# A change to a kernel

A Trainium2 kernel in raw Bass. Each change is traced through the code before it is run; then its result is given, and at the end why.

## The inputs

From the reference program:

~~~python
D_MODEL = 1024
BATCH = 1
SEQ = 256
DEPTH = 2
F32 = jnp.float32
EPS = 1e-6
MEM_LEN = 256
MAX_POS_OFFSET = 1024
SSM_WIDTH = 512
SSM_GROUP = 16
SSM_GROUPS = SSM_WIDTH // SSM_GROUP
SSM_STATE = 64
DT_MIN = 1e-3
DT_MAX = 1e-1
ATT_HEAD_DIM = 64
ATT_SLOTS = 4
DIL_PAIRS = ((128, 1), (512, 4), (2048, 16))
N_DIL = len(DIL_PAIRS)
ATT_HEADS = ATT_SLOTS * N_DIL
ATT_WIDTH = ATT_HEADS * ATT_HEAD_DIM
ATT_OUT = ATT_SLOTS * ATT_HEAD_DIM
BLOCK = 128
ROPE_THETA = 10000.0
X_HEADS = 4
X_HEAD_DIM = 128
X_WIDTH = X_HEADS * X_HEAD_DIM
N_BRANCH = 3
IN_COLS = SSM_WIDTH + 3 * ATT_WIDTH + X_WIDTH + N_BRANCH * D_MODEL
D_FF = 2816
N_EXPERTS = 8
TOP_K = 2
D_FF_EXPERT = 3584
N_DENSE = (DEPTH + 1) // 2
N_MOE = DEPTH // 2
kernel_name = 'hybrid_s5_dilated_memory_moe_block'
~~~

The reference program's inputs, by name, type and shape:

~~~text
x: float32 [1, 256, 1024]
mem: float32 [1, 256, 1024]
positions: int32 [1, 256]
norm_mix: float32 [2, 1024]
w_in: float32 [2, 1024, 6400]
ssm_a_re: float32 [2, 32, 64]
ssm_a_im: float32 [2, 32, 64]
ssm_log_dt: float32 [2, 32]
ssm_b_re: float32 [2, 32, 64, 16]
ssm_b_im: float32 [2, 32, 64, 16]
ssm_c_re: float32 [2, 32, 16, 64]
ssm_c_im: float32 [2, 32, 16, 64]
ssm_d: float32 [2, 512]
ssm_w_glu: float32 [2, 512, 1024]
w_ssm_out: float32 [2, 512, 1024]
att_q_norm: float32 [2, 64]
att_k_norm: float32 [2, 64]
w_att_out: float32 [2, 256, 1024]
norm_mem: float32 [2, 1024]
w_mem_kv: float32 [2, 1024, 1024]
mem_q_norm: float32 [2, 128]
mem_k_norm: float32 [2, 128]
w_mem_out: float32 [2, 512, 1024]
w_o: float32 [2, 1024, 1024]
norm_ffn: float32 [2, 1024]
ffn_w_gate: float32 [1, 1024, 2816]
ffn_w_up: float32 [1, 1024, 2816]
ffn_w_down: float32 [1, 2816, 1024]
moe_w_router: float32 [1, 1024, 8]
moe_w_gate: float32 [1, 8, 1024, 3584]
moe_w_up: float32 [1, 8, 1024, 3584]
moe_w_down: float32 [1, 8, 3584, 1024]
~~~

## The kernel

This version passes the check below. Parts that the changes do not touch are left out, as marked.

~~~python
import math
from contextlib import ExitStack
import numpy as np
import concourse.bass as bass
from concourse import mybir
F32 = mybir.dt.float32
F32R = mybir.dt.float32r
I32 = mybir.dt.int32
ALU = mybir.AluOpType
ACT = mybir.ActivationFunctionType
AX = mybir.AxisListType
P = 128
BANK = 512
# ... lines 14 to 21 left out
def decoder_trunk(nc, x_in, mem_in, positions, norm_mix, w_in, a_re, a_im, log_dt, b_re, b_im,
# ... lines 23 to 25 left out
    _, SEQ, D = x_in.shape
    MEM = mem_in.shape[1]
    L = norm_mix.shape[0]
    C = SEQ // P
    KD = D // P
    COLS = w_in.shape[2]
    GROUPS, STATE = a_re.shape[1:]
# ... lines 33 to 43 left out
    XD = g_mq.shape[1]
# ... lines 45 to 47 left out
    FF = ffn_gate.shape[2]
    NE = router.shape[2]
    FE = moe_gate.shape[3]
    assert SEQ == MEM == 2 * P and 2 * STATE == P and L == 2 and HD == 64 and XD == P
    TILE = 2048
    KT = TILE // BANK
    R = 3
# ... lines 55 to 58 left out
    NF = FF // 256
    FFN_TILES = 3 * NF
# ... lines 61 to 66 left out
    def sem(name):
        if name not in sems:
            sems[name] = ctx.enter_context(nc.semaphore(name))
        return sems[name]
    def buffers(stack):
        return lambda name, shape, dt=F32: stack.enter_context(nc.sbuf_tensor(name, shape, dt))
    with ctx:
        sb = buffers(ctx)
        ps = ctx.enter_context(nc.psum_tensor("ps", [P, 8, BANK], F32))
        x = sb("x", [P, C, D])
        h = sb("h", [P, C, D])
        def renamed(name, shape, dt):
            with ExitStack() as place:
                return place.enter_context(nc.sbuf_tensor(name, shape, dt))
# ... lines 81 to 86 left out
        ring = sb("ring", [P, R, TILE])
        ident = sb("ident", [P, P])
        ones = sb("ones", [P, P])
        before = sb("before", [P, P])
# ... lines 91 to 99 left out
        rs = sb("rs", [P, 4])
# ... lines 101 to 139 left out
        first = ExitStack()
        sb1 = buffers(first)
# ... lines 142 to 146 left out
        first.close()
# ... lines 148 to 167 left out
        gate_act = fb("gate_act", [P, BANK])
        act_out = fb("act_out", [P, BANK])
        dense_only = ExitStack()
        hT_hi = buffers(dense_only)("hT_hi", [P, KD, SEQ], F32R)
        hT_lo = buffers(dense_only)("hT_lo", [P, KD, SEQ], F32R)
# ... lines 173 to 185 left out
        gate = fb("gate", [P, C, NE])
# ... lines 187 to 190 left out
        def flat(t):
            names = "abcd"[:len(t.shape) - 1]
            return t[:].rearrange(f"p {' '.join(names)} -> p ({' '.join(names)})")
        def spread(a, axis, n):
            a = a.unsqueeze(axis)
            shape = list(a.shape)
            shape[axis] = n
            return a.to_broadcast(shape)
# ... lines 199 to 212 left out
        omT = (xT_hi[:, KT:KT + XH], xT_lo[:, KT:KT + XH])
# ... lines 214 to 222 left out
        def blocks(w, k0, k1, n0, n1):
            return w[k0 * P:k1 * P, n0:n1].rearrange("(k p) n -> p k n", p=P)
        def mix_tiles(l):
            t = [blocks(w_mem_kv[l], KT * i, KT * i + KT, BANK * n, BANK * n + BANK)
                 for n in range(2) for i in range(2)]
            t += [blocks(w_in[l], KT * i, KT * i + KT, BANK * n, BANK * n + BANK)
                  for n in range(IN_FULL - 1) for i in range(2)]
            t += [blocks(w_glu[l], 0, KT, BANK * n, BANK * n + BANK) for n in (1, 0)]
            t += [blocks(w_in[l], KT * i, KT * i + KT, BANK * n, BANK * n + BANK)
                  for n in range(IN_FULL - 1, IN_FULL) for i in range(2)]
            t += [blocks(w_in[l], 0, KD, IN_FULL * BANK, COLS)]
            t += [blocks(w_ssm_out[l], 0, KT, BANK * n, BANK * n + BANK) for n in range(2)]
            t += [blocks(w_att_out[l], 0, 2, 0, D)]
            t += [blocks(w_mem_out[l], 0, KT, BANK * n, BANK * n + BANK) for n in range(2)]
            t += [blocks(w_o[l], KT * i, KT * i + KT, BANK * n, BANK * n + BANK)
                  for i in range(2) for n in range(2)]
# ... lines 239 to 244 stand in the diff
            pairs_ = ("middle", "column")
            for kind in (*pairs_ * 2, *pairs_ * (IN_FULL - 1), "column", "column", *pairs_, "column", "transposes",
                         "column", "column", "two columns", "column", "column", "middle", "middle", "column", "column"):
                if kind == "middle":
                    mid += 1
                    uses.append(("middle_tiles_used", mid))
                else:
                    col += 2 if kind == "two columns" else 1
                    if kind != "transposes":
# ... lines 254 to 275 left out
        VALUE_COL = 2 + (IN_FULL - 1) + 2
        SOUT_COL = VALUE_COL + 3
# ... lines 278 to 292 left out
        BASE = [0, MIX_TILES + FFN_TILES]
# ... lines 294 to 299 left out
            queue.dma_start(dt16[:], log_dt[l].rearrange("(j g) -> j g", g=2)).then_inc(rates, 16)
        def load_matrices(queue, l):
            s = lparams[l]
            for r, w in enumerate((b_re, b_im)):
                queue.dma_start(b_raw[:, r], w[l].rearrange("(j g) p c -> (g p) j c", g=2)).then_inc(s, 16)
            for r, w in enumerate((c_re, c_im)):
                for half in range(2):
                    queue.dma_start(c_raw[:, r, :, half * STATE:(half + 1) * STATE],
# ... lines 308 to 314 stand in the diff
                        sp.wait_ge(sem("lo_ready"), i - MIX_TILES + 1 + R * shift)
# ... lines 316 to 323 stand in the diff
                    sem("par_loaded"), 16)
            o = 3 * L * KD
            for g, n in ((ssm_d, L * KS), (g_mq, L), (g_mk, L)):
                sp.dma_start(par_rows[o:o + n, :], g.rearrange("l (k p) -> (l k) p", p=P)).then_inc(sem("par_loaded"), 16)
                o += n
            for i in range(2):
                load(i, mix_tiles(0)[i])
            load_rates(nc.sync, 0)
            sp.dma_start(x[:], x_in[0].rearrange("(c p) d -> p c d", p=P)).then_inc(sem("x_loaded"), 16)
            load(2, mix_tiles(0)[2])
            sp.dma_start(pos_i[:], positions.rearrange("o (c p) -> p (o c)", p=P)).then_inc(sem("pos_loaded"), 16)
            load_matrices(nc.sync, 0)
            for l in range(L):
                sp.dma_start(gqk[:, l, 0, :], g_q[l:l + 1, :].to_broadcast([P, HD])).then_inc(params, 16)
                sp.dma_start(gqk[:, l, 1, :], g_k[l:l + 1, :].to_broadcast([P, HD])).then_inc(params, 16)
            for l in range(L):
                for i, src in enumerate(mix_tiles(l)):
                    if l > 0 or i >= R:
# ... lines 342 to 359 stand in the diff
            sp.wait_ge(sem("slot_used"), L * (UNITS + 2))
            sp.wait_ge(sem("probsT_ready"), L * UNITS)
            def load_e(c, src, turn, first=False):
                if not first:
                    sp.wait_ge(sem("lo_ready"), FFN_TILES + RM * (turn - 1) + c % RM + 1)
                v = ring_e[:, c % RM, :].rearrange("p (k n) -> p k n", n=src.shape[2])
                sp.dma_start(v, src).then_inc(full_e[c % RM], 16)
            def moe_src(e, f, i):
                w = (moe_gate, moe_gate, moe_up, moe_up)[i]
                src = w[0].rearrange("e k n -> (e k) n")[
                    bass.ds(e * D + (i % 2) * KT * P, KT * P), bass.ds(f * BANK, BANK)]
                return src.rearrange("(k p) n -> p k n", p=P)
            def moe_down_src(e, f, i):
                src = moe_down[0].rearrange("e k n -> (e k) n")[
                    bass.ds(e * FE + f * BANK + i * 2 * P, 2 * P), :]
                return src.rearrange("(k p) n -> p k n", p=P)
            def expert_loads(e, turn0, first):
                for i in range(4):
                    load_e(i, moe_src(e, 0, i), turn0, first)
                for i in range(2):
                    load_e(4 + i, moe_src(e, 1, i), turn0, first)
# ... lines 381 to 384 left out
                with sp.Fori(2, NFE) as f:
# ... lines 386 to 394 left out
            with sp.Fori(1, NE) as e:
                expert_loads(e, NFE * e, False)
            sp.wait_ge(sem("routed"), 1)
            busiest = sp.value_load(most[0:1, 0:1])
            with sp.If(busiest > P):
                with sp.Fori(0, NE) as e:
                    expert_loads(e, NFE * NE + NFE * e, False)
            sp.wait_ge(sem("x_final"), 1)
            sp.dma_start(out[0].rearrange("(c p) d -> p c d", p=P), x[:]).then_inc(sem("stored"), 16)
            sp.wait_ge(sem("stored"), 16)
        @block.gpsimd
        def _(pool):
# ... lines 407 to 430 left out
            def rsqrt_mean(dst, src, count, of, done):
                pool.wait_ge(*of)
                chain(nc.gpsimd.tensor_scalar(src, src, 1.0 / count, EPS, ALU.mult, ALU.add))
                nc.gpsimd.tensor_tensor(dst, src, half_neg[:, 0:src.shape[1]], ALU.pow).then_inc(done, 1)
            rsqrt_mean(rs[:, 0:C], ss[:, 0:C], D, (sem("mem_squared"), 1), sem("mem_rs"))
            for l in range(L):
                rsqrt_mean(rs[:, 2:2 + C], ss[:, 2:2 + C], D, (sem("x_squared"), 2 * l + 1), sem("x_rs"))
# ... lines 438 to 448 left out
                rsqrt_mean(rs[:, 2:2 + C], ss[:, 2:2 + C], D, (sem("x_squared"), 2 * l + 2), sem("x_rs"))
        @block.tensor
        def _(pe):
            tr = [0]
            used = [0]
            def batch(ins, wait=None):
# ... lines 455 to 459 left out
                for a in ins:
                    o = ps[0:a.shape[1], 4 + tr[0] % 4, col:col + a.shape[0]]
                    last = nc.tensor.transpose(o, a, ident[0:a.shape[0], 0:a.shape[0]])
# ... lines 463 to 465 left out
            def tile(n, width=BANK):
                pe.wait_ge(full[n % R], 16 * (n // R + 1))
                return ring[:, n % R, :].rearrange("p (k n) -> p k n", n=width)
            def split_product(o, x_hi, x_lo, w_hi, w_lo, first, end):
                nc.tensor.matmul(o, x_hi, w_hi, start=first, stop=False, skip_group_check=True)
                nc.tensor.matmul(o, x_hi, w_lo, start=False, stop=False, skip_group_check=True)
                return nc.tensor.matmul(o, x_lo, w_hi, start=False, stop=end, skip_group_check=True)
# ... lines 473 to 480 left out
            def part(n, i, tiles, lhs, k_tile, width=BANK, between=None):
                pair = 2 * (acc[0] % 2)
# ... lines 483 to 485 left out
                if split:
                    w_hi, w_lo = split_weights(n + i, width)
                else:
                    w = tile(n + i, width)
                for c in range(C):
                    for k in range(k_tile):
                        kk = i * k_tile + k
                        o, t = ps[:, pair + c, 0:width], slice(c * P, (c + 1) * P)
                        first, end = kk == 0, kk == tiles * k_tile - 1
# ... lines 495 to 510 left out
            def out_half_part(n, i, half, between=None):
                if i == 0:
                    pe.wait_ge(sem("columns_used"), acc[0] + half - 1)
                pair = 2 * ((acc[0] + half) % 2)
                w_hi, w_lo = split_weights(n + 2 * i + half)
                for c in range(C):
                    for k in range(KT):
                        kk, t = i * KT + k, slice(c * P, (c + 1) * P)
# ... lines 519 to 523 left out
            def block_pairs(src, k0, k1, wait):
                for k in range(k0, k1, 2):
                    batch([src[:, c, (k + i) * P:(k + i + 1) * P] for i in range(2) for c in range(C)], wait)
            def mixer(l):
# ... lines 528 to 549 left out
                block_pairs(x, 0, KD, (sem("x_loaded"), 16) if l == 0 else (sem("x_ready"), 1))
# ... lines 551 to 604 left out
                def scores(u):
# ... lines 606 to 613 left out
                    for g in range(NG):
                        hd = g * SLOTS + s
                        o = HD * (hd % 2)
                        bank, col = 4 + g * nk // BANK, g * nk % BANK
                        last = nc.tensor.matmul(ps[:, bank, col:col + nk], qkT[o:o + HD, 0, hd // 2, c * P:(c + 1) * P],
# ... lines 619 to 626 left out
                def weigh_values(u):
                    nb = blocks_of(u)
                    for b in range(nb):
                        if u >= ATT_UNITS:
                            hd, kc = (u - ATT_UNITS) % 2 * 2 + b // 2, b % 2
                            o, v = 2 * P + b // 2 * XD, kv[:, kc, XW + hd * XD:XW + (hd + 1) * XD]
                            first, end = kc == 0, kc == 1
                        else:
# ... lines 635 to 638 left out
                            first, end = b == 0, b == nb - 1
                        last = nc.tensor.matmul(ps[:, 5, o:o + v.shape[1]], pT[:, b * P:(b + 1) * P], v,
                                                start=first, stop=end, skip_group_check=True)
                    return last
                for s in range(UNITS + 2):
# ... lines 644 to 656 left out
                    if s < len(FILL):
# ... lines 658 to 662 left out
                        elif t == "transposes":
                            pe.wait_ge(sem("glu_done"), l + 1)
                            pe.wait_ge(sem("columns_used"), acc[0] - 1)
                            pair = 2 * (acc[0] % 2)
                            for q in range(KS):
                                for c in range(C):
                                    col = (q % 2 * C + c) * P
                                    last = nc.tensor.transpose(ps[:, pair + q // 2, col:col + P],
# ... lines 671 to 677 left out
                        else:
                            part(n_in + 2 * t + (2 if t == IN_FULL - 1 else 0), i, 2, xT, KT)
# ... lines 680 to 688 left out
                w_hi, w_lo = split_weights(n + 2, D)
                for half in range(2):
                    pair = 2 * (acc[0] % 2)
                    pe.wait_ge(sem("columns_used"), acc[0] - 1)
                    o = slice(half * BANK, (half + 1) * BANK)
                    for c in range(C):
                        for k in range(2):
                            t = slice(c * P, (c + 1) * P)
                            last = split_product(ps[:, pair + c, :], oT[0][:, k, t], oT[1][:, k, t], w_hi[:, k, o],
                                                 w_lo[:, k, o], k == 0, k == 1)
# ... lines 699 to 702 left out
                part(n + 4, 0, 1, omT, KS, between=lambda: block_pairs(merged, 0, KT, (sem("merged_ready"), 2 * l + 1)))
# ... lines 704 to 706 left out
                block_pairs(merged, KT, KD, (sem("merged_ready"), 2 * l + 2))
                out_half_part(n, 0, 1)
                pe.wait_ge(sem("transposed_used"), batches_to(l, "merged"))
                out_half_part(n, 1, 0)
                out_half_part(n, 1, 1, between=lambda: block_pairs(x, 0, KT, (sem("x_half_ready"), l + 1)))
                acc[0] += 2
            def split_tile(m, width, shift=0):
                pe.wait_ge(sem("lo_ready"), m + 1 + shift)
# ... lines 715 to 727 stand in the diff
                    for j in range(2):
                        for c in range(C):
                            last = nc.tensor.transpose(ps[:, 2, j * SEQ + c * P:j * SEQ + (c + 1) * P],
                                                       act_out[:, c * 256 + j * P:c * 256 + (j + 1) * P], ident[:])
                    last.then_inc(sem("actT_done"), 1)
                def down(f, m, shift, first, end, between=None, lhs=(aT_hi, aT_lo)):
                    pe.wait_ge(sem("actT_ready"), f)
                    w_hi, w_lo = split_tile(m, D, shift)
                    for c in range(C):
                        for half in range(2):
                            for j in range(2):
                                t = slice(j * SEQ + c * P, j * SEQ + (c + 1) * P)
                                last = split_product(ps[:, 4 + 2 * c + half, :], lhs[0][:, t], lhs[1][:, t],
                                                     w_hi[:, j, half * BANK:(half + 1) * BANK],
                                                     w_lo[:, j, half * BANK:(half + 1) * BANK],
                                                     first and j == 0, end and j == 1)
                        if c == 0 and between is not None:
# ... lines 745 to 771 stand in the diff
                step(NF - 1, 3 * (NF - 2), False, NF)
                down(NF, FFN_TILES - 1, 0, False, True, lhs=(end_hi, end_lo))
            def experts():
                block_pairs(x, KT, KD, (sem("x_mixed"), 2))
                pe.wait_ge(sem("router_loaded"), 16)
                for half in range(2):
                    pe.wait_ge(sem("transposed_used"), batches_to(1, "ffn") - 2 + 2 * half)
                    for c in range(C):
                        for k in range(half * KT, (half + 1) * KT):
# ... lines 781 to 799 left out
                def hidden(bank, m, shift):
                    for i in range(2):
                        w_hi, w_lo = split_tile(m + i, BANK, shift)
                        for k in range(KT):
                            kk = i * KT + k
                            last = split_product(ps[:, bank, :], xe_hi[:, kk, :], xe_lo[:, kk, :], w_hi[:, k, :],
                                                 w_lo[:, k, :], kk == 0, kk == KD - 1)
                        if i == 0:
                            last.then_inc(sem("split_used"), 1)
                    last.then_inc(sem("split_used"), 1)
                def act_transposes(a):
                    pe.wait_ge(sem("act_ready"), a)
                    for j in range(4):
                        last = nc.tensor.transpose(ps[:, 2, j * P:(j + 1) * P], act_out[:, j * P:(j + 1) * P], ident[:])
                    last.then_inc(sem("actT_done"), 1)
                def down(a, m, shift, first, end, between=None, lhs=(aT_hi, aT_lo)):
                    pe.wait_ge(sem("actT_ready"), a)
                    for i in range(2):
                        w_hi, w_lo = split_tile(m + i, D, shift)
                        for half in range(2):
                            for j in range(2):
                                t = slice((2 * i + j) * P, (2 * i + j + 1) * P)
                                last = split_product(ps[:, 4 + half, :], lhs[0][:, t], lhs[1][:, t],
                                                     w_hi[:, j, half * BANK:(half + 1) * BANK],
                                                     w_lo[:, j, half * BANK:(half + 1) * BANK],
                                                     first and i == 0 and j == 0, end and i == 1 and j == 1)
                        if i == 0:
                            last.then_inc(sem("split_used"), 1)
                            if between is not None:
                                act_transposes(between)
                    last.then_inc(sem("split_used"), 1)
                def gate_first(e, gathers):
                    pe.wait_ge(sem("xe_ready"), gathers)
                    pe.wait_ge(sem("silu_done"), NF + NFE * e)
                    hidden(0, FFN_TILES, MOE_TILES * e)
                def expert(e, gathers, last_one):
                    a0 = NF + NFE * e
                    s0 = MOE_TILES * e
                    M = FFN_TILES
                    pe.wait_ge(sem("act_ready"), a0)
                    hidden(1, M + 2, s0)
# ... lines 841 to 844 left out
                    def step(f, shift, first, between=None):
                        pe.wait_ge(sem("silu_done"), a0 + f)
                        hidden(0, M + 4, shift)
                        act_transposes(a0 + f)
                        if first and not last_one:
                            gather(gathers + 1)
                        hidden(1, M + 6, shift)
                        down(a0 + f, M + 8, shift, first, False, between)
                    step(1, s0, True)
                    with pe.Fori(2, NFE - 1) as f:
                        step(f, s0 + 6 * (f - 1), False)
                    step(NFE - 1, s0 + 6 * (NFE - 2), False, a0 + NFE)
# ... lines 857 to 861 left out
                    for c in range(C):
                        t = slice(c * P, (c + 1) * P)
                        for half in range(2):
                            o = ps[:, ADD_BANKS[2 * c + half], :]
                            d = slice(half * BANK, (half + 1) * BANK)
# ... lines 867 to 869 left out
                def one_pass(base, gathers):
                    gather(gathers + 1)
                    gate_first(base, gathers + 1)
                    with pe.Fori(0, NE - 1) as e:
# ... lines 874 to 886 left out
        def _(act):
# ... lines 888 to 902 left out
            def weights_high(l, count=1):
                for _ in range(count):
# ... lines 905 to 908 left out
                    act.wait_ge(full[n % R], 16 * (n // R + 1))
                    if m - l * len(SPLIT) >= 2:
                        act.wait_ge(*mixer_use(l, SPLIT[m - l * len(SPLIT) - 2]))
                    nc.scalar.activation(hi_m[:, (m + 1) % 2, :], ring[:, n % R, :], ACT.Copy).then_inc(
                        sem("mixer_hi_ready"), 1)
            def take_columns(dst):
                act.wait_ge(sem("columns_done"), cols[0] + 1)
                pair = 2 * (cols[0] % 2)
                for c in range(C):
                    last = nc.scalar.activation(dst[:, c, :], ps[:, pair + c, 0:dst.shape[2]], ACT.Copy,
                                                scale=rs[:, 2 + c:3 + c])
# ... lines 920 to 926 left out
            def mixer(l):
# ... lines 928 to 930 left out
                if l == 0:
# ... lines 932 to 934 left out
                    for q in range(0, KD, 2):
# ... lines 936 to 939 left out
                        for i in range(2):
                            last = nc.scalar.activation(xT_hi[:, q + i, :], b[:, i * SEQ:(i + 1) * SEQ], ACT.Copy,
                                                        scale=gains[:, 1, 0, q + i:q + i + 1])
# ... lines 943 to 1004 left out
                def head_squares(src, o, dim, heads, sums, scrap):
                    act.wait_ge(sem("columns_used"), cols[0])
                    for c in range(C):
                        for hd in range(heads):
                            last = nc.scalar.activation(scrap(c, hd), src[:, c, o + hd * dim:o + (hd + 1) * dim],
                                                        ACT.Square, accum_out=sums(c, hd))
                    return last
                for n in range(2, SSM_COLS + 1):
# ... lines 1013 to 1025 left out
                    for i, (src, o) in enumerate(((z, MQ0), (kv, 0))):
                        if n == SQUARES_AT[2 + i]:
                            last = head_squares(src, o, XD, XH, lambda c, hd: rm[:, i, c, hd:hd + 1],
# ... lines 1029 to 1041 left out
                for s in range(UNITS + 2):
# ... lines 1043 to 1047 left out
                    if s < ATT_UNITS:
                        w = NG * (s // SLOTS + 1) * P
                        act.wait_ge(sem("max_ready"), UNITS * l + s + 1)
                        nc.scalar.activation(pr[:, s % 2, 0:w], sc[:, s % 2, 0:w], ACT.Exp, scale=-1.0,
                                             bias=stat[:, s, 0:1], accum_out=stat[:, s, 1:2]).then_inc(
                                                 sem("probs_ready"), 1)
                    elif s < UNITS:
                        c, hd = (s - ATT_UNITS) // 2, (s - ATT_UNITS) % 2 * 2
                        act.wait_ge(sem("max_ready"), UNITS * l + s + 1)
                        for i in range(2):
                            last = nc.scalar.activation(
                                pr[:, s % 2, i * MEM:(i + 1) * MEM], ps[:, 4, i * MEM:(i + 1) * MEM], ACT.Exp,
                                scale=XD ** -0.5, bias=rm[:, 0, c, hd + i:hd + i + 1],
# ... lines 1061 to 1064 left out
                    if s < len(FILL):
                        t, i = FILL[s]
                        if t == "glu":
                            if i == 0:
                                act.wait_ge(sem("columns_done"), cols[0] + 1)
                                act.wait_ge(sem("columns_used"), cols[0])
                                pair = 2 * (cols[0] % 2)
                                nc.scalar.activation(sig, ps[:, pair:pair + 2, :], ACT.Sigmoid).then_inc(
# ... lines 1073 to 1078 left out
                        elif t == "transposes":
                            act.wait_ge(sem("columns_done"), cols[0] + 1)
                            pair = 2 * (cols[0] % 2)
                            nc.scalar.activation(flat(soT_hi), flat_banks(pair, 2), ACT.Copy).then_inc(
# ... lines 1083 to 1102 left out
                for q in range(0, XH, 2):
                    operand_high(omT[0], q)
                weights_high(l, 3)
                for q in range(0, KT, 2):
                    operand_high(xT_hi, q)
                weights_high(l)
                for q in range(KT, KD, 2):
                    operand_high(xT_hi, q)
                weights_high(l, 2)
# ... lines 1112 to 1129 stand in the diff
                        for i in range(2):
                            last = nc.scalar.activation(hT_hi[:, q + i, :], b[:, i * SEQ:(i + 1) * SEQ], ACT.Copy,
                                                        scale=gains[:, 2, 0, q + i:q + i + 1])
                        last.then_inc(sem("hT_hi_ready"), 1)
# ... lines 1134 to 1171 stand in the diff
                    act.wait_ge(sem("split_used"), FFN_TILES - 2 + i)
                    weights_high(1)
            def experts():
                def split(c, M, s, turn):
                    hi_part(ring_e[:, c % RM, :], (full_e[c % RM], 16 * (turn + 1)), M, s)
                for q in range(0, KT, 2):
                    from_batch(pairs(hT, q, lambda k: gains[:, 2, 1, k:k + 1]))
                act.wait_ge(sem("columns_done"), COL_TILES * L)
                split(0, FFN_TILES, 0, 0)
                for q in range(KT, KD, 2):
                    from_batch(pairs(hT, q, lambda k: gains[:, 2, 1, k:k + 1]))
                act.wait_ge(sem("x_mixed"), L)
                sum_squares(2, x, "x_squared")
                split(1, FFN_TILES + 1, 0, 0)
                act.wait_ge(sem("logits_ready"), 1)
                act.wait_ge(sem("x_rs"), 2 * L)
                for c in range(C):
                    last = nc.scalar.activation(lg[:, c, :], lg[:, c, :], ACT.Exp, scale=rs[:, 2 + c:3 + c])
                last.then_inc(sem("routes_exp"), 1)
                split(2, FFN_TILES + 2, 0, 0)
# ... lines 1192 to 1194 left out
                def expert(e, gathers, last_one):
                    a0 = NF + NFE * e
                    t0 = NFE * e
                    s0 = MOE_TILES * e
                    M = FFN_TILES
                    def silu(a, gate_done):
                        act.wait_ge(sem("split_used"), gate_done)
                        act.wait_ge(sem("act_ready"), a)
                        nc.scalar.activation(gate_act[:], ps[:, 0, :], ACT.Silu).then_inc(sem("silu_done"), 1)
                    def act_hi(a, down_done, dst=aT_hi):
                        act.wait_ge(sem("actT_done"), a)
                        act.wait_ge(sem("split_used"), down_done)
                        nc.scalar.activation(dst[:, 0:BANK], ps[:, 2, :], ACT.Copy).then_inc(sem("aT_hi_ready"), 1)
                    split(3, M + 3, s0, t0)
                    silu(a0, M + s0 + 2)
                    def step(f, s, turn):
                        for i in range(4):
                            split(4 + i, M + 4 + i, s, turn + (4 + i) // RM)
                        act_hi(a0 + f, M + s + 4)
                        split(8, M + 8, s, turn + 1)
                        silu(a0 + f, M + s + 6)
                        split(9, M + 9, s, turn + 1)
                    with act.Fori(1, NFE) as f:
                        step(f, s0 + 6 * (f - 1), t0 + f - 1)
                    split(4, M + MOE_TILES - 2, s0, t0 + NFE - 1)
                    act_hi(a0 + NFE, M + s0 + 1, last_hi)
                    split(5, M + MOE_TILES - 1, s0, t0 + NFE - 1)
                    if not last_one:
                        act.wait_ge(sem("split_used"), M + s0 + MOE_TILES - 4)
# ... lines 1224 to 1228 left out
                    act.wait_ge(sem("split_used"), M + s0 + MOE_TILES)
# ... lines 1230 to 1232 left out
                def one_pass(base, gathers):
                    if base:
                        for i in range(3):
                            split(i, FFN_TILES + i, MOE_TILES * base, NFE * base)
                    gathered_high(gathers + 1)
                    with act.Fori(0, NE - 1) as e:
# ... lines 1239 to 1250 left out
        def _(dve):
# ... lines 1252 to 1324 left out
            def ssm_setup(l):
# ... lines 1326 to 1368 left out
                for r, (p, q, op) in enumerate(((f_re, f_im, ALU.subtract), (f_im, f_re, ALU.add))):
                    V.tensor_tensor(b_tmp, b_raw[:, 0], p, ALU.mult)
                    chain(V.tensor_tensor(b_tmp2, b_raw[:, 1], q, ALU.mult))
                    for g in range(2):
                        rows = slice(g * STATE, (g + 1) * STATE)
# ... lines 1374 to 1478 left out
            def attention(l):
# ... lines 1480 to 1492 left out
                for s in range(UNITS + 2):
# ... lines 1494 to 1523 left out
                    if s == GLU_AT + 2:
                        dve.wait_ge(sem("columns_used"), COL_TILES * l + VALUE_COL - 1)
                        dve.wait_ge(sem("columns_done"), COL_TILES * l + VALUE_COL)
                        pair = 2 * ((VALUE_COL - 1) % 2)
                        V.tensor_tensor(sout, ps[:, pair:pair + 2, :], sig, ALU.mult).then_inc(sem("columns_used"), 1)
                        dve.wait_ge(sem("columns_used"), COL_TILES * l + VALUE_COL)
                        V.memset(stat[:, 0, 3:4], 0.0).then_inc(sem("glu_done"), 1)
                    if s >= 1 and FILL[s - 1][0] == "transposes":
                        dve.wait_ge(sem("soT_hi_ready"), l + 1)
                        pair = 2 * ((SOUT_COL - 1) % 2)
                        V.tensor_tensor(flat(soT_lo), ps[:, pair:pair + 2, :].rearrange("p b n -> p (b n)"),
# ... lines 1535 to 1538 left out
            def gated(b, half):
                dve.wait_ge(sem("columns_done"), cols[0] + 1)
                pair = 2 * (cols[0] % 2)
                g = gate_of(b, half)
                dst = merged[:, :, half * BANK:(half + 1) * BANK] if b == 0 else g
                V.tensor_tensor(dst, ps[:, pair:pair + 2, :], g, ALU.mult).then_inc(sem("columns_used"), 1)
                cols[0] += 1
            def add_branch(b, half):
                o = slice(half * BANK, (half + 1) * BANK)
# ... lines 1548 to 1553 left out
            def residual(l, half):
                dve.wait_ge(sem("columns_done"), cols[0] + 1)
                pair = 2 * (cols[0] % 2)
                o = slice(half * BANK, (half + 1) * BANK)
                cols[0] += 1
                V.tensor_tensor(x[:, :, o], ps[:, pair:pair + 2, :], x[:, :, o], ALU.add).then_inc(
                    sem("columns_used"), 1)
                dve.wait_ge(sem("columns_used"), cols[0])
                V.memset(mark[:], 0.0).then_inc(sem("x_mixed" if half else "x_half_ready"), 1)
            def merge(l):
# ... lines 1564 to 1579 left out
                operand_low(xT, 0, KT, batches_to(l, "mem_out"))
# ... lines 1581 to 1584 left out
                operand_low(xT, KT, KD, batches_to(l, "mem_out"))
                weights_low(l, 2)
                residual(l, 0)
            def lo_part(src, m, shift):
                dve.wait_ge(sem("hi_ready"), m + 1 + shift)
                last = V.tensor_tensor(lo[:, m % H, :], src, hi[:, m % H, :].bitcast(F32), ALU.subtract)
                last.then_inc(sem("lo_ready"), 1)
            def act_low(a, hi_=aT_hi, lo_=aT_lo):
                dve.wait_ge(sem("aT_hi_ready"), a)
                V.tensor_tensor(lo_[:, 0:BANK], ps[:, 2, :], hi_[:, 0:BANK].bitcast(F32), ALU.subtract).then_inc(
                    sem("actT_ready"), 1)
            def act_product(a, up_done):
                dve.wait_ge(sem("split_used"), up_done)
                dve.wait_ge(sem("silu_done"), a)
                V.tensor_tensor(act_out[:], ps[:, 1, :], gate_act[:], ALU.mult).then_inc(sem("act_ready"), 1)
            def dense():
                def split(m, shift):
                    n_ = MIX_TILES + m
                    lo_part(ring[:, n_ % R, :], m, 3 * shift)
                for half in range(2):
                    if half == 1:
                        residual(0, 1)
                    split(half, 0)
                    for q in range(half * KT, (half + 1) * KT, 2):
                        dve.wait_ge(sem("hT_hi_ready"), q // 2 + 1)
                        for i in range(2):
                            b = ps[:, 4 + (batches_to(0, "merged") + q // 2) % 4, i * SEQ:(i + 1) * SEQ]
                            last = V.scalar_tensor_tensor(out=hT_lo[:, q + i, :], in0=b,
                                                          scalar=gains[:, 2, 0, q + i:q + i + 1],
# ... lines 1614 to 1644 stand in the diff
                dve.wait_ge(sem("split_used"), FFN_TILES)
                for c in range(C):
                    last = V.tensor_tensor(x[:, c, :], ps[:, 4 + 2 * c:6 + 2 * c, :].rearrange("p b n -> p (b n)"),
                                           x[:, c, :], ALU.add)
                last.then_inc(sem("x_ready"), 1)
                dve.wait_ge(sem("x_ready"), 1)
            def route():
                for c in range(1):
                    V.memset(slot_of[:], -1.0)
# ... lines 1654 to 1658 left out
                lo_part(ring_e[:, 0, :], FFN_TILES, 0)
# ... lines 1660 to 1686 left out
            def route_weights():
                dve.wait_ge(sem("routes_exp"), 1)
                chain(V.tensor_tensor(gate[:], lg[:], sel[:], ALU.mult))
                chain(V.tensor_reduce(rstat[:, 2:4], gate[:], AX.X, ALU.add))
                chain(V.reciprocal(rstat[:, 2:4], rstat[:, 2:4]))
                chain(V.tensor_tensor(gate[:], gate[:], spread(rstat[:, 2:4], 2, NE), ALU.mult))
                lo_part(ring_e[:, 1, :], FFN_TILES + 1, 0)
            def experts():
                route()
                def dispatch(e):
                    for c in range(C):
                        last = V.tensor_scalar(disp[:, c, :], ramp[:, 0:P], slot_of[:, c, bass.ds(e, 1)], None,
# ... lines 1699 to 1708 left out
                def split(c, M, s):
                    lo_part(ring_e[:, c % RM, :], M, s)
                def add_rows(e_here, e):
                    dve.wait_ge(sem("added"), 4 * e + 1)
                    for c in range(C):
                        for half in range(2):
                            i = 2 * c + half
                            o = slice(half * BANK, (half + 1) * BANK)
                            dve.wait_ge(sem("combined"), 4 * e + i + 1)
                            V.scalar_tensor_tensor(x[:, c, o], ps[:, ADD_BANKS[i], :],
                                                   gate[:, c, bass.ds(e_here, 1)], x[:, c, o], ALU.mult,
                                                   ALU.add).then_inc(sem("added"), 1)
                def expert(e_here, e, gathers, first_one, last_one):
                    a0 = NF + NFE * e
                    s0 = MOE_TILES * e
                    M = FFN_TILES
# ... lines 1725 to 1735 left out
                    def step(f, s, first=False):
                        for i in range(2 if first else 0, 4):
                            split(4 + i, M + 4 + i, s)
                        act_low(a0 + f)
                        split(8, M + 8, s)
                        if first and not last_one:
                            scale_gathered(gathers + 1)
                        split(9, M + 9, s)
                        act_product(a0 + f + 1, M + s + 8)
                    step(1, s0, True)
                    with dve.Fori(2, NFE) as f:
# ... lines 1747 to 1800 left out
def kernel(**inputs):
# ... lines 1802 to 1811 left out
    shape = inputs["x"].shape
# ... lines 1813 to 1816 left out
~~~

## The check

Each version is built for the chip and then run in the instruction-level simulator with its race detector on. The run must end, and the outputs must be finite and agree with the reference within bounds. A version can fail by a data race, a semaphore race, a deadlock, NaN or inf, wrong values, a read of memory that it has not written, or a refusal by the build. The simulator fills memory that was never written with NaN and refuses most reads of bytes that still belong to an earlier tile.

## Change 1, to the kernel above

~~~diff
--- before.py
+++ after.py
@@ -239,6 +239,7 @@
             assert len(t) == MIX_TILES
             return t
         full = [sem(f"tile_arrived_{r}") for r in range(R)]
+        up_full = [sem(f"up_columns_arrived_{r}") for r in range(R)]
         COL_TILES = 2 + IN_FULL + 1 + 2 + 1 + 3 * 2 + 2
         def tile_uses():
             uses, col, mid = [], 0, 0
@@ -308,7 +309,7 @@
                                    w[l].rearrange("(q g) c p -> (g c) q p", q=4)).then_inc(s, 16)
         @block.sync
         def _(sp):
-            def load(n, src, shift=0):
+            def load(n, src, shift=0, blocks_=None, cols_=slice(None)):
                 if n >= R:
                     i = n - R if n < BASE[1] + R else n - R - BASE[1]
                     if MIX_TILES <= i and n < BASE[1] + R:
@@ -316,8 +317,9 @@
                     else:
                         name, count = USES[i]
                         sp.wait_ge(sem(name), count + (0 if n < BASE[1] + R else {"columns_done": COL_TILES}.get(name, MIDDLE)))
-                v = ring[:, n % R, :].rearrange("p (k n) -> p k n", n=src.shape[2])
-                sp.dma_start(v, src).then_inc(full[n % R], 16)
+                v = ring[:, n % R, :].rearrange("p (k n) -> p k n", k=blocks_ or src.shape[1])
+                sp.dma_start(v[:, :, cols_], src).then_inc(full[n % R], 16)
+                return v
             sp.dma_start(h[:], mem_in[0].rearrange("(c p) d -> p c d", p=P)).then_inc(sem("mem_loaded"), 16)
             for i, g in enumerate((norm_mix, norm_mem, norm_ffn)):
                 sp.dma_start(par_rows[i * L * KD:(i + 1) * L * KD, :], g.rearrange("l (k p) -> (l k) p", p=P)).then_inc(
@@ -342,18 +344,22 @@
                         load(BASE[l] + i, src)
                 if l == 0:
                     n0 = MIX_TILES
-                    def gate_tile(w, f):
-                        return w[0][:, bass.ds(f * 256, 256)].rearrange("(k p) n -> p k n", p=P)
+                    def load_pair(n, f, half, shift=0):
+                        rows = slice(half * KT * P, (half + 1) * KT * P)
+                        gate, up = (w[0][rows, bass.ds(f * 256, 256)].rearrange("(k p) n -> p k n", p=P)
+                                    for w in (ffn_gate, ffn_up))
+                        v = load(n, gate, shift, KT, slice(0, 256))
+                        sp.dma_start(v[:, :, 256:BANK], up).then_inc(up_full[n % R], 16)
                     def down_tile(f):
                         return ffn_down[0][bass.ds(f * 256, 256), :].rearrange("(k p) n -> p k n", p=P)
-                    load(n0, gate_tile(ffn_gate, 0))
-                    load(n0 + 1, gate_tile(ffn_up, 0))
-                    load(n0 + 2, gate_tile(ffn_gate, 1))
-                    load(n0 + 3, gate_tile(ffn_up, 1))
+                    load_pair(n0, 0, 0)
+                    load_pair(n0 + 1, 0, 1)
+                    load_pair(n0 + 2, 1, 0)
+                    load_pair(n0 + 3, 1, 1)
                     load(n0 + 4, down_tile(0))
                     with sp.Fori(2, NF) as f:
-                        load(n0 + 5, gate_tile(ffn_gate, f), f - 2)
-                        load(n0 + 6, gate_tile(ffn_up, f), f - 2)
+                        load_pair(n0 + 5, f, 0, f - 2)
+                        load_pair(n0 + 6, f, 1, f - 2)
                         load(n0 + 7, down_tile(f - 1), f - 2)
                     load(n0 + 3 * NF - 1, down_tile(NF - 1))
             sp.dma_start(rt[:], router[0].rearrange("(k p) e -> p k e", p=P)).then_inc(sem("router_loaded"), 16)
@@ -715,13 +721,15 @@
                 return (hi[:, m % H, :].rearrange("p (k n) -> p k n", n=width),
                         lo[:, m % H, :].rearrange("p (k n) -> p k n", n=width))
             def dense():
-                def hidden(bank, m, shift):
-                    w_hi, w_lo = split_tile(m, 256, shift)
+                def hidden(m, half, shift=0, between=None):
+                    w_hi, w_lo = split_tile(m, BANK, shift)
                     for c in range(C):
-                        for k in range(KD):
-                            last = split_product(ps[:, bank, c * 256:(c + 1) * 256], hT_hi[:, k, c * P:(c + 1) * P],
-                                                 hT_lo[:, k, c * P:(c + 1) * P], w_hi[:, k, :], w_lo[:, k, :],
-                                                 k == 0, k == KD - 1)
+                        for k in range(KT):
+                            kk, tt = half * KT + k, slice(c * P, (c + 1) * P)
+                            last = split_product(ps[:, c, :], hT_hi[:, kk, tt], hT_lo[:, kk, tt], w_hi[:, k, :],
+                                                 w_lo[:, k, :], kk == 0, kk == KD - 1)
+                        if c == 0 and between is not None:
+                            between()
                     last.then_inc(sem("split_used"), 1)
                 def act_transposes(f):
                     pe.wait_ge(sem("act_ready"), f)
@@ -745,27 +753,14 @@
                             act_transposes(between)
                     last.then_inc(sem("split_used"), 1)
                 def step(f, shift, first, between=None):
-                    pe.wait_ge(sem("silu_done"), f)
-                    hidden(0, 2, shift)
                     act_transposes(f)
-                    hidden(1, 3, shift)
+                    hidden(2, 0, shift)
+                    hidden(3, 1, shift)
                     down(f, 4, shift, first, False, between)
-                def hidden_half(bank, m, half):
-                    w_hi, w_lo = split_tile(m, 256)
-                    for c in range(C):
-                        for k in range(half * KT, (half + 1) * KT):
-                            last = split_product(ps[:, bank + c, 0:256], hT_hi[:, k, c * P:(c + 1) * P],
-                                                 hT_lo[:, k, c * P:(c + 1) * P], w_hi[:, k, :], w_lo[:, k, :],
-                                                 k == 0, k == KD - 1)
-                    if half == 1:
-                        last.then_inc(sem("split_used"), 1)
                 pe.wait_ge(sem("transposed_used"), batches_to(0, "ffn") - 2)
-                hidden_half(0, 0, 0)
-                block_pairs(x, KT, KD, (sem("x_mixed"), 1))
-                hidden_half(2, 1, 0)
+                hidden(0, 0, between=lambda: block_pairs(x, KT, KD, (sem("x_mixed"), 1)))
                 pe.wait_ge(sem("transposed_used"), batches_to(0, "ffn"))
-                hidden_half(0, 0, 1)
-                hidden_half(2, 1, 1)
+                hidden(1, 1)
                 step(1, 0, True)
                 with pe.Fori(2, NF - 1) as f:
                     step(f, 3 * (f - 1), False)
@@ -1112,18 +1107,21 @@
                 cols[0] += 8
             def flat_banks(b, n):
                 return ps[:, b:b + n, :].rearrange("p b n -> p (b n)")
-            def hi_part(src, src_full, m, shift, after=True):
+            def hi_part(src, src_full, m, shift, after=True, up=None):
                 act.wait_ge(*src_full)
+                if up is not None:
+                    act.wait_ge(*up)
                 if after:
                     act.wait_ge(sem("split_used"), m - H + 1 + shift)
                 nc.scalar.activation(hi[:, m % H, :], src, ACT.Copy).then_inc(sem("hi_ready"), 1)
             def dense():
-                def split(m, shift, after=True):
+                def split(m, shift, after=True, pair=None):
                     n = MIX_TILES + m
-                    hi_part(ring[:, n % R, :], (full[n % R], 16 * (n // R + 1 + shift)), m, 3 * shift, after)
+                    up = None if pair is None else (up_full[n % R], 16 * pair)
+                    hi_part(ring[:, n % R, :], (full[n % R], 16 * (n // R + 1 + shift)), m, 3 * shift, after, up)
                 for half in range(2):
                     act.wait_ge(sem("columns_done"), COL_TILES - 1 + half)
-                    split(half, 0, False)
+                    split(half, 0, False, 1)
                     for q in range(half * KT, (half + 1) * KT, 2):
                         act.wait_ge(sem("transposed"), emptied[0] + 1)
                         b = ps[:, 4 + emptied[0] % 4, :]
@@ -1134,38 +1132,39 @@
                         emptied[0] += 1
                 act.wait_ge(sem("x_mixed"), 1)
                 sum_squares(2, x, "x_squared")
-                def silu(gate_done, first=False):
+                def silu(gate_done):
                     act.wait_ge(sem("split_used"), gate_done)
                     for c in range(C):
                         o = slice(c * 256, (c + 1) * 256)
-                        last = nc.scalar.activation(gate_act[:, o], ps[:, c, 0:256] if first else ps[:, 0, o], ACT.Silu,
-                                                    scale=rs[:, 2 + c:3 + c])
+                        last = nc.scalar.activation(gate_act[:, o], ps[:, c, 0:256], ACT.Silu, scale=rs[:, 2 + c:3 + c])
                     last.then_inc(sem("silu_done"), 1)
                 def act_hi(f, dst=aT_hi):
                     act.wait_ge(sem("actT_done"), f)
                     nc.scalar.activation(dst[:, 0:BANK], ps[:, 2, :], ACT.Copy).then_inc(sem("aT_hi_ready"), 1)
                 def step(f, s, wait_act):
-                    split(2, s)
-                    split(3, s)
                     if wait_act:
                         act.wait_ge(sem("split_used"), 3 * f - 1)
                     act_hi(f)
                     split(4, s)
+                    split(5, s, pair=f + 1)
                     act.wait_ge(sem("act_ready"), f)
-                    silu(3 * f)
-                split(2, 0, False)
+                    silu(3 * f + 1)
+                    split(6, s, pair=f + 2)
+                split(2, 0, False, 1)
                 act.wait_ge(sem("x_rs"), 2)
-                silu(1, True)
-                split(3, 0)
-                act_hi(1)
-                split(4, 0)
-                act.wait_ge(sem("act_ready"), 1)
-                silu(3)
+                silu(2)
+                split(3, 0, pair=2)
+                step(1, 0, False)
                 for k in range(KD):
                     last = nc.scalar.activation(xT_hi[:, k, :], memT[:, k, :], ACT.Copy, scale=gains[:, 1, 1, k:k + 1])
                 last.then_inc(sem("memory_hi_ready"), 1)
-                with act.Fori(2, NF) as f:
+                with act.Fori(2, NF - 1) as f:
                     step(f, f - 1, True)
+                act.wait_ge(sem("split_used"), 3 * NF - 4)
+                act_hi(NF - 1)
+                split(FFN_TILES - 2, 0)
+                act.wait_ge(sem("act_ready"), NF - 1)
+                silu(3 * NF - 2)
                 split(FFN_TILES - 1, 0)
                 act_hi(NF, end_hi)
                 for i in range(2):
@@ -1614,31 +1613,35 @@
                                                           in1=hT_hi[:, q + i, :].bitcast(F32), op0=ALU.mult,
                                                           op1=ALU.subtract)
                         last.then_inc(sem("transposed_used"), 1)
-                def dense_product(a, up_done, first=False):
+                def dense_product(a, up_done):
                     dve.wait_ge(sem("split_used"), up_done)
                     dve.wait_ge(sem("silu_done"), a)
                     for c in range(C):
                         o = slice(c * 256, (c + 1) * 256)
-                        last = V.scalar_tensor_tensor(out=act_out[:, o], in0=ps[:, 2 + c, 0:256] if first else ps[:, 1, o],
+                        last = V.scalar_tensor_tensor(out=act_out[:, o], in0=ps[:, c, 256:BANK],
                                                       scalar=rs[:, 2 + c:3 + c],
                                                       in1=gate_act[:, o], op0=ALU.mult, op1=ALU.mult)
                     last.then_inc(sem("act_ready"), 1)
                 split(2, 0)
                 dve.wait_ge(sem("x_rs"), 2)
-                dense_product(1, 2, True)
+                dense_product(1, 2)
+                split(3, 0)
                 def step(f, s):
-                    split(3, s)
                     act_low(f)
                     split(4, s)
+                    split(5, s)
                     dense_product(f + 1, 3 * f + 1)
+                    split(6, s)
                 step(1, 0)
                 dve.wait_ge(sem("memory_hi_ready"), 1)
                 for q in range(0, KD, 2):
                     last = memory_low(1, q)
                 last.then_inc(sem("memT_scaled"), 1)
-                with dve.Fori(2, NF) as f:
-                    split(2, f - 1)
+                with dve.Fori(2, NF - 1) as f:
                     step(f, f - 1)
+                act_low(NF - 1)
+                split(FFN_TILES - 2, 0)
+                dense_product(NF, 3 * NF - 2)
                 split(FFN_TILES - 1, 0)
                 act_low(NF, end_hi, end_lo)
                 weights_low(1, 2)
~~~

### Trace

1. Hunks in order.
   - `up_full`: three new semaphores, one per ring slot.
   - `load`: the view is now sized by `k=`, gets a column slice, and returns `v`.
   - sync FFN loads: `load_pair` fills a slot with a half of K (4 blocks), gate in columns 0:256 and up in 256:512. The two DMAs signal `full` and `up_full`.
   - PE: `hidden(m, half)` writes `ps[:, c, :]` (banks 0 and 1, 512 wide). `step` loses its `silu_done` wait and puts the transposes first. `hidden_half` goes away.
   - ACT: `hi_part` gains the wait `up`. Splits are reordered, the loop stops at NF-1 and a tail is peeled.
   - DVE: `dense_product` reads `ps[:, c, 256:BANK]`; splits reordered, tail peeled.

2. Constants: SEQ 256, C=2, KD=8, KT=4, R=3, FF=2816, so NF=11 and FFN_TILES=33. H is set in an unseen line. `hi[:, m % H, :]` is indexed with static m while the shift moves by 3, which fits H=3, and so does `split(2, ..., False)` without a release wait. H=3 is used below.

3. Does the new view alter the other tiles? The slot has 2048 elements. Mixer tiles are 4x512, the last `w_in` piece is 8x(6400-6144)=8x256, `w_att_out` is 2x1024, and down tiles are 2x1024. Every k·n is 2048, so `k=src.shape[1]` gives the same n. For pairs, k=4 gives n=512, and the two slices 0:256 and 256:512 fill the slot. The row slice 0:512 or 512:1024 is inside D, and f=10 ends at column 2816. No part of the slot stays unwritten.

4. Can the up DMA overwrite a slot still in use? From tile 3 on it follows `load` on the sync stream, after `sp.wait_ge(sem("lo_ready"), i - MIX_TILES + 1 + R * shift)`; tiles 0 to 2 wait in `load` for the use of the mixer tile in their slot. For m=5, f=2 that is 3, so tile 2 has been split by both ACT and DVE. For m=29, f=10, it is 27. The wait covers both DMAs.

5. Counts of `up_full`. Slots by m mod 3: residue 0 receives m=0,3,6,...,30; residue 1 only m=1; residue 2 receives m=2,5,...,29. ACT waits:
   - m=0,1,2: pair 1, right.
   - m=3: pair 2, second arrival on residue 0, right.
   - `split(5, s, pair=f + 1)` at f=1 is m=5, second on residue 2; at f=9 it is m=29, tenth, pair 10.
   - `split(6, s, pair=f + 2)` at f=1 is m=6, third; at f=9 it is m=30, eleventh, pair 11.
   
   Two DMAs on one of these semaphores are never in flight together: the later load needs `lo_ready` of the earlier tile, and that tile's hi split has waited for both arrivals. The Trainium skill's DMA page warns of early completions that fill a shared count; separate `full` and `up_full` semaphores avoid that here. Layer 1's `full` counts are untouched by up arrivals, still one increment of 16 per tile.

6. PE order: tiles 0, 1, then `step(f)` takes 3f-1, 3f, 3f+1. At f=10 that is 29, 30, 31, then `down(NF, 32)`. The loads agree: m=4 is down(0), m=7 down(1), m=31 down(9), m=32 down(10). Each adds one to `split_used`, so tile m leaves m+1.

7. Accumulation: bank c opens at kk==0 in the half-0 tile and is resumed by the half-1 tile. Does some other start fall in the bank between? c=0 uses bank 0 and c=1 bank 1; the `between` transposes go to banks 4 to 7. The skill's PSUM page limits a `first_mm` clear to its own bank, so the partial sums survive. Output is 512 fp32, exactly one bank.

8. Is the removed `silu_done` wait needed? Banks 0 and 1 are read by ACT's silu f and DVE's product f. `act_transposes(f)` waits `act_ready` >= f, and that product waited `silu_done` >= f. Both reads therefore finish before `hidden(2)` opens. ACT and DVE now share a bank, gate half and up half, which would be a collision if simultaneous. `dve.wait_ge(sem("silu_done"), a)` comes before the product, and that increment is on silu's last activation. PE is past the bank by `split_used` 3f+1. No two engines meet.

9. First use of banks 0 and 1: COL_TILES=26, so out-halves 24 and 25 use pairs 0 and 2. PE reached `block_pairs(x, 0, KT, x_half_ready)`, which follows residual(0,0)'s read of pair 0. Bank 2 is first written by `act_transposes(1)`, after `act_ready` 1, which DVE signals after residual(0,1). Bank 2 is rewritten only after act_low(f), since product f+1 follows it on DVE's FIFO, and `down(f)` also waited `actT_ready` f. Closed.

10. hT: `hidden(0, 0)` reads kk 0..3 after batches-2, and `hidden(1, 1)` reads 4..7 after the full `transposed_used`. `last` in `hidden(0)` is reassigned by c=1, so the release follows the final read.

11. Start-up for deadlock. ACT: splits 0, 1, then batches that PE produces in `between`, which needs only lo of tile 0 and residual(0,1). Then split(2), silu(2) on tiles 0 and 1 done, split(3) needing `split_used` 1 and a load released by lo 0. DVE: split(2), product 1, split(3). PE transposes 1, runs tiles 2 and 3. ACT act_hi(1), split(4) (needs 2), split(5) (needs 3, tile 2 done), silu(4) (tile 3 done), split(6) (needs 4). DVE matches in the order act_low, 4, 5, product(2,4), 6. PE's down needs lo 5 and `actT_ready` 1, both earlier. No cycle.

12. Middle f=5: ACT waits 14 (down tile 13 done) before overwriting aT_hi; splits 16, 17, 18; silu waits 16, tile 15. PE needs lo 16 for tile 15, made by split(6) at f=4. Loads of 17 and 18 need lo 15 and 16, already present.

13. Tail: the loops end at f=9 with split 30. ACT then waits 29 = 3·10-1, act_hi(10), split(31), silu(31) on tile 30, split(32), act_hi(11). DVE: act_low(10), split 31, product(11, 31), split 32, act_low(11). PE in down(10) waits `act_ready` 11, whose chain needs only `split_used` 31. Totals: hi_ready 33, silu_done 1+9+1=11, act_ready 11. The experts' base NF still holds, and layer 1's waits 31 and 32 keep the same tile meaning.

14. gate_act is rewritten by silu f+1 after `act_ready` f; act_out by product f+1 after act_low(f), which implies the transposes finished. In the product only one tensor input is in PSUM, a legal form. Whether three more semaphores fit cannot be counted from printed lines; 256 exist.

15. Weighing: no fault was met. The riskiest new access is the shared bank between gate and up with the dropped PE wait; `pe.wait_ge(sem("act_ready"), f)` together with DVE's `silu_done` wait closes it. What remains is the unseen H and semaphore total. The forecast is a pass.

Verdict before the run: it passes the check (chance of passing: 92 in 100).

### Result

The version passed the check. It also gave the right result on a Trainium2 chip.

## Why change 1 passed

A near version failed with a semaphore race:

~~~text
SemaphoreRace: SP (I-159) increments semaphore 120:up_half_arrived_0 from 16 to 32 and is not ordered after Activation (I-5898)'s wait for it >= 16, which can be met by SP (I-153) (incremented it to 16) and also by this update: on hardware the wait may pass after either.
~~~

From that version to this one:

~~~diff
--- before.py
+++ after.py
@@ -240,4 +240,5 @@
             return t
         full = [sem(f"tile_arrived_{r}") for r in range(R)]
+        up_full = [sem(f"up_columns_arrived_{r}") for r in range(R)]
         COL_TILES = 2 + IN_FULL + 1 + 2 + 1 + 3 * 2 + 2
         def tile_uses():
@@ -349,5 +350,5 @@
                                     for w in (ffn_gate, ffn_up))
                         v = load(n, gate, shift, KT, slice(0, 256))
-                        sp.dma_start(v[:, :, 256:BANK], up).then_inc(sem(f"up_half_arrived_{half}"), 16)
+                        sp.dma_start(v[:, :, 256:BANK], up).then_inc(up_full[n % R], 16)
                     def down_tile(f):
                         return ffn_down[0][bass.ds(f * 256, 256), :].rearrange("(k p) n -> p k n", p=P)
@@ -1117,9 +1118,9 @@
                 def split(m, shift, after=True, pair=None):
                     n = MIX_TILES + m
-                    up = None if pair is None else (sem(f"up_half_arrived_{pair[1]}"), 16 * (pair[0] + 1))
+                    up = None if pair is None else (up_full[n % R], 16 * pair)
                     hi_part(ring[:, n % R, :], (full[n % R], 16 * (n // R + 1 + shift)), m, 3 * shift, after, up)
                 for half in range(2):
                     act.wait_ge(sem("columns_done"), COL_TILES - 1 + half)
-                    split(half, 0, False, (0, half))
+                    split(half, 0, False, 1)
                     for q in range(half * KT, (half + 1) * KT, 2):
                         act.wait_ge(sem("transposed"), emptied[0] + 1)
@@ -1146,12 +1147,12 @@
                     act_hi(f)
                     split(4, s)
-                    split(5, s, pair=(f + 1, 0))
+                    split(5, s, pair=f + 1)
                     act.wait_ge(sem("act_ready"), f)
                     silu(3 * f + 1)
-                    split(6, s, pair=(f + 1, 1))
-                split(2, 0, False, (1, 0))
+                    split(6, s, pair=f + 2)
+                split(2, 0, False, 1)
                 act.wait_ge(sem("x_rs"), 2)
                 silu(2)
-                split(3, 0, pair=(1, 1))
+                split(3, 0, pair=2)
                 step(1, 0, False)
                 for k in range(KD):
~~~

The place most likely to break is the extra arrival count for the up columns. `sp.dma_start(v[:, :, 256:BANK], up).then_inc(up_full[n % R], 16)` gives each ring slot its own count. The second arrival on a slot comes from the tile three later, and `load` first waits `sp.wait_ge(sem("lo_ready"), i - MIX_TILES + 1 + R * shift)`. That value follows DVE's split, which waits `hi_ready`, which follows ACT's `act.wait_ge(*up)` for the earlier tile. So each increment is ordered after the previous wait: tile 3 needs `lo_ready` 1, tile 5 needs 3, tile 29 needs 27.

The near version counted by half, in `up_half_arrived_0`. Tiles 0 and 2 both raise it, but they sit in different slots. The load of tile 2 waits only for its own slot's mixer tile, neither for ACT's wait on tile 0 nor for the arrival of tile 0's up columns. The message reports exactly this: I-159 raises 16 to 32, unordered after ACT's wait for 16. I-153 and I-159 are likely the up loads of tiles 0 and 2.

The rule is the message's: a wait must not be open to a later update that is ordered neither after the wait nor after the increments it counts. The Trainium skill's DMA page gives the chip side, one semaphore per in-flight slot, because early engine completions of a second DMA can fill the count. The near version on a chip: not run.

The trace in hindsight. The forecast was right. Step 5 decided it: it listed the tiles per slot and tied each later load to `lo_ready` of the tile before it, which is the order the near version lacked. Recounted: 11 arrivals for tiles 0, 3 to 30, one for tile 1, 10 for tiles 2, 5 to 29, matching pairs 11, 1 and 10. Steps 12 and 13 also recount: 14, 16 and 29, 31, with 33 splits and 11 products.



Step 2 inferred H=3 because its line is left out; the printed waits and the pass agree with it. Step 14 left the semaphore total open; the build and run settle that it fits.

To carry over. When a ring tile gains a second DMA with its own semaphore, check that each increment is ordered after the wait for the previous one, or after the previous increment itself. Here a count per ring slot inherits that order from the slot's reuse wait, while a count per tile half, shared across slots, does not.
